# A change to a kernel

A Trainium2 kernel in raw Bass. Each change is traced through the code before it is run; then its result is given, and at the end why.

## The inputs

From the reference program:

~~~python
D_MODEL = 1024
BATCH = 1
SEQ = 512
DEPTH = 1
N_MEM = 256
D_MIX = D_MODEL
D_HYENA = D_MIX // 2
HYENA_GROUPS = 8
HYENA_ORDER = 2
D_MLSTM = D_MIX - D_HYENA
MLSTM_HEADS = 4
MLSTM_HEAD_DIM = D_MLSTM // MLSTM_HEADS
MLSTM_CHUNK = 64
FILTER_BANDS = 16
FILTER_EMB = 1 + 2 * FILTER_BANDS
FILTER_HIDDEN = 64
FILTER_DIRS = 2
FILTER_CH = HYENA_ORDER * FILTER_DIRS * D_HYENA
FILTER_OUT_SCALE = 0.05
DECAY_TARGET = 1e-2
SHORT_DECAY_PCT = 0.3
LONG_DECAY_PCT = 1.5
XATTN_HEADS = 4
XATTN_HEAD_DIM = D_MODEL // XATTN_HEADS
D_FF = 4 * D_MODEL
EPS = 1e-6
HY_COLS = (HYENA_ORDER + 1) * D_HYENA
ML_QK_COLS = 2 * D_MLSTM
ML_GATE_COLS = 4 * MLSTM_HEADS
D_IN_PROJ = HY_COLS + ML_QK_COLS + 2 * D_MLSTM + ML_GATE_COLS
CHUNK = 64
CONV_WIDTH = D_MODEL
CONV_GROUPS = 16
CONV_K = 3
LRU_WIDTH = D_MODEL
LRU_HEADS = 16
LRU_HEAD_DIM = LRU_WIDTH // LRU_HEADS
LRU_CONV_K = 4
LRU_C = 8.0
D_FF_2 = ((-(-8 * D_MODEL // 3)) + 255) // 256 * 256
RMS_EPS = 1e-6
def setup_inputs(seed=0):
    out = dict(first_inputs(seed))
    for name, value in second_inputs(seed + 1).items():
        if name != "x":
            out[name + "_2"] = value
    return out
def setup_inputs(seed=0):
    import zlib
    import numpy as np
    out = dict(_drawn_inputs(seed))
    spreads = {}
    factors = {'hy_filt_freq1': 8.0,
     'hy_filt_freq2': 8.0,
     'hy_norm_g': 4.124,
     'ml_conv_b': 4.245,
     'ml_norm_g': 3.862,
     'norm_x_g': 8.0,
     'norm_mem_g': 8.0,
     'norm_ff_g': 2.793,
     'lru_ba_2': 24.096,
     'lru_bx_2': 8.0,
     'gate_bias_2': 8.0,
     'ln2_g_2': 4.804}
    for name, (base, spread) in spreads.items():
        noise = np.random.default_rng([zlib.crc32(name.encode()), seed]).standard_normal(out[name].shape)
        drawn = base * np.exp(spread * noise) if base else spread * noise
        out[name] = jnp.asarray(drawn.astype(out[name].dtype))
    for name, factor in factors.items():
        out[name] = (out[name] * factor).astype(out[name].dtype)
    return out
~~~

## The kernel

This version passes the check below. Parts that the changes do not touch are left out, as marked.

~~~python
import math
from contextlib import ExitStack
import numpy as np
import concourse.bass as bass
from concourse import mybir
F32 = mybir.dt.float32
F32R = mybir.dt.float32r
ALU = mybir.AluOpType
ACT = mybir.ActivationFunctionType
AX = mybir.AxisListType
P = 128
T = 512
TT = T // P
HALF = T // 2
D = 1024
KT = D // P
MEM = 256
EPS = 1e-6
RING = 4
STRIP = 8 * P
N_VO, N_SPEC, N_GATE, N_QK, N_Z, N_HY = 8, 3, 1, 8, 12, 4
N_KV, N_SQ, N_FF, N_IN, N_MG, N_FFN = 16, 8, 64, 48, 32, 68
S_VO = 0
S_SPEC = S_VO + N_VO
S_GATE = S_SPEC + N_SPEC
S_QK = S_GATE + N_GATE
S_Z = S_QK + N_QK
S_HY = S_Z + N_Z
S_WOUT = S_HY + 2 * N_HY + N_KV
S_WQ = S_WOUT + N_SQ
S_XO = S_WQ + N_SQ
S_FF = S_XO + N_SQ
S_IN = S_FF + N_FF
S_MG = S_IN + N_IN
# ... lines 35 to 44 stand in the diff
E_WOUT = E_Z + N_Z
E_WQ = E_WOUT + N_SQ
E_XO = E_WQ + N_SQ
E_FF = E_XO + N_SQ
# ... lines 49 to 54 left out
STEPS = 4 * 2 * TT
BLOCKS = N_Z * KT
# ... lines 57 to 72 left out
def blocks_after(step):
    return BLOCKS_FIRST + (BLOCKS - BLOCKS_FIRST) * (step + 1) // STEPS
def first_step(blocks):
    return next(n for n in range(STEPS) if blocks_after(n) >= blocks)
class Chain:
    def __init__(self, eng, sem):
        self.eng, self.sem, self.n, self.off = eng, sem, 0, 0
    def add(self, ins):
        ins.then_inc(self.sem, 1)
        self.n += 1
    def sync(self):
        self.eng.wait_ge(self.sem, self.off + self.n)
# ... lines 85 to 102 left out
def build(nc, A, out):
    ctx = ExitStack()
    with ctx:
        def at(name, cols, offset, dt=F32):
            return nc.alloc_sbuf_tensor_at("m_" + name, [P, cols], dt, offset=SBUF0 + offset)
        def sem(name):
            return ctx.enter_context(nc.semaphore(name))
# ... lines 110 to 135 left out
        HB = at("HB", 2 * T, 184 * KB + 128)
# ... lines 137 to 153 left out
        ZH = at("ZH", TT * T, 136 * KB + 128, F32R)
        ZL = at("ZL", TT * T, 144 * KB + 128, F32R)
        QH = [at("QH0", 4 * T, 96 * KB, F32R), at("QH1", 4 * T, 128 * KB, F32R)]
        sq_y = at("sq_y", 2 * T, 72 * KB)
        QL = at("QL", 8 * T, 32 * KB, F32R)
        skip = at("skip", 2 * T, 120 * KB)
        qs = at("qs", 4 * T, 64 * KB)
        x_res = at("x_res", KT * T, 136 * KB + 128)
        ftmp = at("ftmp", 2 * T, 188 * KB + 128)
# ... lines 163 to 198 left out
        s0 = at("s0", T, small + 9760)
        s1 = at("s1", T, small + 11808)
# ... lines 201 to 208 left out
        ps = ctx.enter_context(nc.psum_tensor("ps", [P, 8, T], F32))
        def tile(buf, k):
            return buf[:, k * T:(k + 1) * T]
# ... lines 212 to 220 left out
        def f(ap):
            return ap.bitcast(F32)
# ... lines 223 to 253 left out
        z_used = sem("z_used")
        kv_out = sem("kv_out")
# ... lines 256 to 280 left out
        z_turned = sem("z_turned")
        z_kept = sem("z_kept")
# ... lines 283 to 298 left out
        m_sums = sem("m_sums")
        n_inv = sem("n_inv")
        n_root = sem("n_root")
        y_ready = sem("y_ready")
# ... lines 303 to 308 stand in the diff
        z_high = sem("z_high")
        z_ready = sem("z_ready")
        freq = sem("freq")
        q_sum = sem("q_sum")
        q_hi = sem("q_hi")
        p_ready = sem("p_ready")
        p_last = sem("p_last")
        sq_in = sem("sq_in")
        sq_out = sem("sq_out")
        mix_hi = sem("mix_hi")
        i_used = sem("i_used")
        i_even = sem("i_even")
# ... lines 321 to 362 left out
        def tokens_of(part):
            return slice(part * HALF, (part + 1) * HALF)
# ... lines 365 to 368 left out
        def causal(n):
            d, j = n // TT % 2, n % TT
            return slice(0, (j + 1) * P) if d else slice(j * P, T)
        def weights(n, tt=None):
            d, j, r = n // TT % 2, n % TT, causal(n)
            at0 = P * (10 + j * (j + 1) // 2) if d else P * (TT * j - j * (j - 1) // 2)
            if tt is None:
                return W[:, at0:at0 + r.stop - r.start]
# ... lines 377 to 382 stand in the diff
            def load(n, slot):
                sp.dma_start(raw[:, slot * STRIP:(slot + 1) * STRIP], A["strips"][n]).then_inc(landed[slot], 16)
            def x_pair(i):
# ... lines 386 to 397 left out
            full, rest = divmod(N_STRIPS - RING, RING)
# ... lines 399 to 414 left out
        def _(pool):
            def low(slot):
                for part in range(2):
                    c = slice(slot * STRIP + part * (STRIP // 2), slot * STRIP + (part + 1) * (STRIP // 2))
                    nc.gpsimd.tensor_tensor(w_lo[:, c], raw[:, c], f(w_hi[:, c]), ALU.subtract).then_inc(lo_ready, 1)
            def lows(first, end):
                full, rest = divmod(end - first, RING)
                if full:
                    with pool.Fori(0, full) as i:
                        for u in range(RING):
                            pool.wait_ge(hi_ready, i * RING + (first + u + 1))
                            low((first + u) % RING)
                for n in range(end - rest, end):
                    pool.wait_ge(hi_ready, n + 1)
                    low(n % RING)
            def product_low(o, j):
                pool.wait_ge(q_hi, o * TT + j + 1)
                b = (j % 2) * 2
                nc.gpsimd.tensor_tensor(QL[:, 2 * j * T:(2 * j + 2) * T], qs[:, b * T:(b + 2) * T],
                                        f(QH[j // 2][:, b * T:(b + 2) * T]), ALU.subtract).then_inc(p_ready, 1)
            for part in range(2):
# ... lines 436 to 454 stand in the diff
                c = slice(slot * STRIP + k * P, slot * STRIP + (k + 1) * P)
                pe.matmul(dst, w_hi[:, c], xh, start=first, stop=False)
                pe.matmul(dst, w_hi[:, c], xl, start=False, stop=False)
                return pe.matmul(dst, w_lo[:, c], xh, start=False, stop=last)
            def strip(n, slot, bank, xh, xl, kt=KT, taken=None, needs=None, counts=None, width=T):
# ... lines 460 to 464 left out
                for k in range(kt):
                    if counts is not None:
                        pe.wait_ge(counts[0], counts[1] + (k + 1))
                    mm = three(ps[:, bank, 0:width], slot, k, xh[:, k * width:(k + 1) * width],
# ... lines 469 to 479 left out
            def unit(q):
# ... lines 481 to 485 left out
                elif q == 1:
                    pe.wait_ge(c_inv, 1)
                elif q == 4:
# ... lines 489 to 500 left out
            def vo_strip(n, units):
# ... lines 502 to 504 left out
                for step in range(2 * TT):
# ... lines 506 to 513 left out
                    a = slice(k * T + tt * P, k * T + (tt + 1) * P)
                    c = slice(slot * STRIP + kk * T, slot * STRIP + (kk + 1) * T)
# ... lines 516 to 546 left out
            for s in range(5):
                n, odd = S_SPEC + s // 2, s in (2, 3)
# ... lines 549 to 554 left out
                for part in ((0, 1), (1, 0), (0, 1), (0, 1), (0,))[s]:
# ... lines 556 to 568 left out
                    if s == 0 and part == 0:
                        pe.wait_ge(vo_kept, N_VO)
                        pe.wait_ge(mem_sum, 1)
                        pe.matmul(ps[:, 4, 0:MEM], ones, s0[:, 0:MEM], start=True, stop=True).then_inc(norm_all, 1)
# ... lines 573 to 583 left out
            def z_turn(m):
                pe.wait_ge(z_conv, m + 1)
                if m:
                    pe.wait_ge(z_kept, m)
                else:
                    pe.wait_ge(vo_kept, N_VO)
                transposed(4, 0).then_inc(z_turned, 1)
            def blocks(first, end):
                for b in range(first, end):
# ... lines 593 to 599 left out
                    mm = three(ps[:, 3 - m % 2, :], n % RING, k, tile(XH, k), tile(XL, k), k == 0, k == KT - 1)
# ... lines 601 to 625 left out
            def outputs(unit):
                hd, d = divmod(unit, 2)
                pe.wait_ge(m_w, TT * (unit + 1))
                if unit:
                    pe.wait_ge(m_outused, unit)
                else:
                    pe.wait_ge(g_colsv, 1)
                for tt in range(TT):
                    js = range(tt, TT) if d else range(tt + 1)
                    for j in js:
                        v = (hd * TT + j) * (P + 1)
                        mm = pe.matmul(ps[:, 6 + tt // 2, (tt % 2) * 256:(tt % 2) * 256 + P + 1],
                                       weights(unit * TT + j, tt), VX[:, v:v + P + 1],
                                       start=(j == js[0]), stop=(j == js[-1]))
                mm.then_inc(m_out, 1)
            row(0)
            pe.wait_ge(evac, E_Z)
            for n in range(STEPS):
# ... lines 644 to 648 left out
                if n % TT == TT - 1 and n < STEPS - 1:
                    row(n // TT + 1)
                blocks(BLOCKS_FIRST if n == 0 else blocks_after(n - 1), blocks_after(n))
                if n == 0:
                    z_turn(0)
                if n % TT == 0 and n:
                    outputs(n // TT - 1)
            outputs(7)
            def back(first, count0, qs=range(4)):
                for q in qs:
# ... lines 659 to 662 left out
                        c = (first + q) * T + tt * P
                        mm = pe.transpose(ps[:, b, tt * P:(tt + 1) * P], TM[:, c:c + P], ident)
                    mm.then_inc(y_back, 1)
# ... lines 666 to 676 stand in the diff
                    mm = three(ps[:, K_BANKS[i], 0:MEM], n % RING, k, NH[:, c], NL[:, c],
                               k == 0, k == KT - 1)
                mm.then_inc(pe_done, 1)
            def values(i):
                n, b = V_STRIPS[i], i // 4 * 2
                pe.wait_ge(lo_ready, (n + 1) * 2)
                if i % 4 == 0:
                    pe.wait_ge(z_used, 10 + i // 4 * 6)
                for mt in range(2):
                    for kk in range(2):
                        k = i % 4 * 2 + kk
                        a = slice(k * MEM + mt * P, k * MEM + (mt + 1) * P)
                        c = slice(n % RING * STRIP + kk * T, n % RING * STRIP + (kk + 1) * T)
                        pe.matmul(ps[:, b + mt, :], NH[:, a], w_hi[:, c], start=(k == 0), stop=False)
                        pe.matmul(ps[:, b + mt, :], NL[:, a], w_hi[:, c], start=False, stop=False)
                        mm = pe.matmul(ps[:, b + mt, :], NH[:, a], w_lo[:, c], start=False, stop=(k == KT - 1))
                mm.then_inc(pe_done, 1)
            def forward(o, j):
                n = HY_STRIPS[o][j // 2]
                pe.wait_ge(lo_ready, (n + 1) * 2)
                for part in range(2):
# ... lines 698 to 702 left out
                    if used is not None:
                        pe.wait_ge(z_used, used)
                    half = (part + j // 2) % 2
                    for k in range(2):
                        mm = three(ps[:, b, :], n % RING, (j % 2) * 4 + part * 2 + k,
                                   tile(ZH, k * 2 + half), tile(ZL, k * 2 + half), k == 0, k == 1)
                    mm.then_inc(pe_done if part and j % 2 else freq, 1)
            def inverse(o, j):
                n = HY_STRIPS[o][2 + j // 2]
                pe.wait_ge(lo_ready, (n + 1) * 2)
# ... lines 713 to 743 stand in the diff
            keys(3)
            inverse(0, TT - 1)
            for i in range(4, KT):
                keys(i)
            pe.wait_ge(z_ready, 6)
            pe.wait_ge(kv_out, KT - 1)
# ... lines 750 to 769 stand in the diff
                for k in ks:
                    mm = three(ps[:, u % 4, :], (S_WOUT + u) % RING, k, tile(XH, k), tile(XL if k >= 4 else YM, k),
                               k == 4, k == 3)
                return mm
            for u in range(4):
                pe.wait_ge(lo_ready, (S_WOUT + u + 1) * 2)
                if u % 2 == 0:
                    pe.wait_ge(kv_out, KT + 2 + u)
# ... lines 778 to 826 left out
            def attended_out(u, ks):
                if ks[0] == 0:
# ... lines 829 to 831 left out
                    elif u < 4:
# ... lines 833 to 973 left out
        def _(act):
            def high(n, slot, count):
                act.wait_ge(landed[slot], count * 16)
                c = slice(slot * STRIP, (slot + 1) * STRIP)
                act.activation(w_hi[:, c], raw[:, c], ACT.Copy).then_inc(hi_ready, 1)
            def ahead(n):
                m = n + 3
                if m < N_STRIPS:
                    high(m, m % RING, m // RING + 1)
# ... lines 983 to 985 left out
            def root(n, dst=rstd):
                act.wait_ge(norm_inv, n + 1)
                c = slice(0, MEM if n == 0 else T)
                act.activation(dst[:, c], s0[:, c], ACT.Sqrt).then_inc(norm_rstd, 1)
# ... lines 990 to 993 left out
            def tiles_out(r, s, e, gain, dh, first=0, second=None):
                for u in range(KT):
# ... lines 996 to 998 left out
                    if dh is not None:
                        act.activation(tile(dh, u), tile(h, u), ACT.Copy, scale=gain(u)).then_inc(x_high, 1)
                    if u >= 2:
                        act.wait_ge(summed, 8 * r + u - 1)
                    act.activation((s0, s1)[u % 2][:], tile(h, u), ACT.Square).then_inc(squared, 1)
# ... lines 1004 to 1010 left out
            act.activation(misc[64:P, 72:73], hid[64:P, 0:1], ACT.Copy).then_inc(achain, 1)
            def x_highs(i):
                act.wait_ge(ld_x[i], 16)
                for k in (2 * i, 2 * i + 1):
                    act.activation(tile(XH, k), tile(x_in, k), ACT.Copy, scale=col("mix_g", k)).then_inc(f_xh, 1)
# ... lines 1016 to 1018 left out
            def unit_high(q):
                act.wait_ge(f_fold, q + 1)
                act.activation(tap_pair(0, q), (evens_, odds)[q % 2][q // 2 % 2][:], ACT.Copy).then_inc(f_hi, 1)
            act.wait_ge(landed[0], 16)
            for part in range(2):
                c = slice(part * T, (part + 1) * T)
                act.activation(w_hi[:, c], raw[:, c], ACT.Copy).then_inc(hi_first, 1)
            act.wait_ge(hi_first, 2)
            act.sem_inc(hi_ready, 1)
# ... lines 1028 to 1049 left out
            act.activation(hneg[:, 1:T], hid[:, 1:T], ACT.Copy, scale=col("sgn")).then_inc(f_neg, 1)
# ... lines 1051 to 1082 left out
            def spectrum(s):
# ... lines 1084 to 1094 left out
                for part in range(2 if s < 4 else 1):
                    for o in range(2):
                        dst = HB[:, o * T:(o + 1) * T] if s == 4 else tile((Hc, Hs)[part], o * TT + s)
                        ins = act.activation(dst, ps[:, (s % 2) * 4 + part * 2 + o, :], ACT.Copy)
# ... lines 1099 to 1102 left out
            def memory_highs(first, end):
                for k in range(first, end):
                    c = slice(k * MEM, (k + 1) * MEM)
                    act.wait_ge(mem_n, k + 1)
                    act.activation(NH[:, c], memf[:, c], ACT.Copy).then_inc(mem_high, 1)
            spectrum(0)
            act.wait_ge(norm_inv, 1)
            act.activation(s1[:, MEM:2 * MEM], s0[:, MEM:2 * MEM], ACT.Sqrt).then_inc(norm_rstd, 1)
# ... lines 1111 to 1120 left out
            act.sem_inc(qk_free, 2)
# ... lines 1122 to 1133 left out
            for u in range(1, N_QK):
# ... lines 1135 to 1137 left out
                if u == 3:
                    act.wait_ge(g_rows, 1)
                    act.activation(gE[0:4, :], gE[0:4, :], ACT.Exp, scale=-1.0).then_inc(g_em, 1)
                    act.activation(gMH[0:4, :], gM[0:4, :], ACT.Copy).then_inc(g_high, 1)
                    act.wait_ge(ld_sel, 16)
                    act.activation(sel_r[0:4, :], sel[0:4, :], ACT.Copy).then_inc(g_high, 1)
            def keep(m):
                act.wait_ge(z_turned, m + 1)
                act.activation(tile(TM, m), ps[:, 4, :], ACT.Copy).then_inc(z_kept, 1)
            def out_squares(hd):
                act.wait_ge(m_o, hd + 1)
                squared = tile(QK, hd) if hd < 2 else tile(sq_y, hd - 2)
                for tt in range(TT):
                    c = slice((12 + hd) * T + tt * P, (12 + hd) * T + (tt + 1) * P)
                    act.activation(squared[:, tt * P:(tt + 1) * P], TM[:, c], ACT.Square,
                                   accum_out=sums[:, hd * TT + tt:hd * TT + tt + 1]).then_inc(m_sums, 1)
            ahead(S_Z)
            ahead(S_Z + 1)
            ahead(S_Z + 2)
            def z_highs(o, k):
# ... lines 1158 to 1164 stand in the diff
            def z_high_of(i):
                act.wait_ge(z_two, 4)
                k, half = divmod(i, 2)
                act.activation(tile(ZH, i).rearrange("p (j c) -> p j c", c=P), tview(0, k + 2 * half), ACT.Copy
                               ).then_inc(z_high, 1)
            def behind(n):
                if n == 1:
                    keep(0)
                for m in range(1, N_Z):
                    if m > 2 and first_step(m * KT + 1) == n - 3:
                        ahead(S_Z + m)
                    if m < N_Z - 2 and first_step(m * KT + 16) == n - 4:
                        keep(m)
                if n > 2 * TT and n % (2 * TT) == 7 and n < STEPS - 1:
                    out_squares(n // (2 * TT) - 1)
                if n == STEPS - 5:
                    act.wait_ge(m_sums, 2 * TT)
                    z_highs(0, 0)
                elif n == STEPS - 3:
                    z_high_of(2)
            act.wait_ge(g_colsv, 1)
            for n in range(STEPS):
# ... lines 1187 to 1194 left out
            for n in range(STEPS, STEPS + 4):
                behind(n)
            def keys_out(i):
                act.wait_ge(pe_done, K_STRIPS[i] + 1)
                act.activation(K[:, i * MEM:(i + 1) * MEM], ps[:, K_BANKS[i], 0:MEM], ACT.Copy
                               ).then_inc(kv_out, 1)
            def values_out(side):
                act.wait_ge(pe_done, V_STRIPS[4 * side + 3] + 1)
                for mt in range(2):
                    act.activation(V[:, mt * D + side * T:mt * D + (side + 1) * T], ps[:, 2 * side + mt, :], ACT.Copy
                                   ).then_inc(kv_out, 1)
            act.wait_ge(m_w, STEPS)
# ... lines 1207 to 1240 stand in the diff
            keys_out(3)
            act.wait_ge(n_inv, 1)
            act.activation(misc[:, 0:16], misc[:, 16:32], ACT.Sqrt).then_inc(n_root, 1)
# ... lines 1244 to 1251 stand in the diff
            keys_out(6)
            ahead(S_HY + 10)
            keys_out(7)
            ahead(S_HY + 11)
            def scaled(hd):
                for tt in range(TT):
                    c = slice((12 + hd) * T + tt * P, (12 + hd) * T + (tt + 1) * P)
                    r = misc[:, hd * TT + tt:hd * TT + tt + 1]
# ... lines 1260 to 1286 stand in the diff
                               ).then_inc(mix_hi, 1)
            act.wait_ge(n_inv, 2)
            act.activation(misc[:, 0:32], misc[:, 32:64], ACT.Sqrt).then_inc(n_root, 1)
            mlstm_high(0)
            mlstm_high(1)
            ahead(S_HY + 21)
            mlstm_high(2)
            mlstm_high(3)
            ahead(S_HY + 22)
            ahead(S_HY + 23)
            values_out(1)
            ahead(S_WOUT)
            for q in range(4):
                act.wait_ge(y_back, 4 + q + 1)
                b = 6 + q % 2
                act.activation(XH[:, q * T:q * T + HALF], ps[:, b, 0:HALF], ACT.Copy, scale=col("hy_g", q)
                               ).then_inc(achain, 1)
                act.activation(XH[:, q * T + HALF:(q + 1) * T], ps[:, b, T - 1:HALF - 1:-1], ACT.Copy,
# ... lines 1305 to 1317 left out
            def turned_copy(hd):
# ... lines 1319 to 1321 left out
                c = slice(hd % 2 * 2 * T, (hd % 2 * 2 + 2) * T)
                act.activation(PT[:, c], ps[:, 2:4, :].rearrange("p a b -> p (a b)"), ACT.Copy).then_inc(s_tcopy, 1)
# ... lines 1324 to 1344 left out
            def lru_turn(mt):
# ... lines 1346 to 1356 left out
                act.activation(uH[:], t2[1][:], ACT.Copy).then_inc(u_high, 1)
                act.wait_ge(a_in, mt + 1)
                act.activation(atap[:], pA[:, 2:T + 2], ACT.Copy, scale=col("ca2", mt)).then_inc(a_tap, 1)
                ahead(n + 3)
                act.wait_ge(a_full, mt + 1)
                act.activation(tile(AH, mt), yA[:], ACT.Copy).then_inc(a_high, 1)
# ... lines 1363 to 1375 left out
                act.activation(l_root[:], s0[:], ACT.Sqrt).then_inc(lru_r, 1)
# ... lines 1377 to 1380 left out
            with act.Fori(0, KT) as m:
                for u in range(4):
                    ahead_in(m, 4, S_MG + u)
                    if u % 2 == 0:
                        act.wait_ge(mg_in, m * 2 + (u // 2 + 1))
                        act.activation((s0, s1)[u // 2][:], (s0, s1)[u // 2][:], ACT.Sigmoid).then_inc(mg_sig, 1)
# ... lines 1387 to 1401 left out
            for u in range(KT - 1):
# ... lines 1403 to 1407 left out
                act.activation((s0, s1)[u % 2][:], tile(h, u), ACT.Square).then_inc(squared, 1)
            act.activation(misc[:, 16:17], ones[:, 0:1], ACT.Sqrt).then_inc(achain, 1)
            act.wait_ge(summed, 32 + KT - 2)
            def half_square(part):
                act.wait_ge(half_sum, part + 1)
                act.activation(s1[:, tokens_of(part)], last_half(part), ACT.Square).then_inc(half_sq, 1)
# ... lines 1414 to 1426 left out
        def _(dve):
            ch = Chain(dve, dchain)
            def split(dh, dl, src, scale, done, n_done=1):
                ch.add(dve.tensor_scalar(dh, src, scale, None, ALU.mult))
                ch.sync()
                dve.scalar_tensor_tensor(dl, src, scale, f(dh), ALU.mult, ALU.subtract).then_inc(done, 1)
            def norm_start(n):
# ... lines 1434 to 1436 left out
                dve.reciprocal(s0[:], s1[:]).then_inc(norm_inv, 1)
# ... lines 1438 to 1467 left out
            def x_low(k):
                dve.wait_ge(f_xh, k + 1)
                dve.scalar_tensor_tensor(tile(XL, k), tile(x_in, k), col("mix_g", k), f(tile(XH, k)),
                                         ALU.mult, ALU.subtract).then_inc(x_ready, 1)
# ... lines 1472 to 1483 left out
            def folded(pair):
# ... lines 1485 to 1487 left out
                odd = odds[pair % 2]
                dve.tensor_tensor(evens_[pair % 2][:], sd_a[:], odd[:], ALU.add).then_inc(f_fold, 1)
                dve.wait_ge(f_fold, 2 * pair + 1)
                dve.tensor_tensor(odd[:], sd_a[:], odd[:], ALU.subtract).then_inc(f_fold, 1)
# ... lines 1492 to 1529 left out
            dve.tensor_scalar(s1[:, 0:MEM], ps[:, 4, 0:MEM], 1.0 / D, EPS, ALU.mult, ALU.add).then_inc(n_read, 1)
# ... lines 1531 to 1533 left out
            dve.reciprocal(s0[:, MEM:2 * MEM], s1[:, 0:MEM]).then_inc(norm_inv, 1)
# ... lines 1535 to 1540 left out
            for k in range(KT):
                c = slice(k * MEM, (k + 1) * MEM)
                dve.wait_ge(mem_high, k + 1)
                dve.tensor_tensor(NL[:, c], memf[:, c], f(NH[:, c]), ALU.subtract).then_inc(mem_ready, 1)
# ... lines 1545 to 1573 left out
            dve.sem_inc(gain_two, 1)
# ... lines 1575 to 1629 left out
            for u in range(1, N_QK):
                qk_convolved(u)
                if u == 4:
                    dve.wait_ge(g_high, 1)
                    dve.tensor_tensor(gML[g, :], gM[g, :], f(gMH[g, :]), ALU.subtract).then_inc(g_low, 1)
            def z_convolved(m):
# ... lines 1636 to 1645 left out
                if m:
                    dve.wait_ge(z_turned, m)
# ... lines 1648 to 1657 left out
            def weigh(n):
# ... lines 1659 to 1661 left out
                c = slice(j * P, (j + 1) * P)
# ... lines 1663 to 1669 left out
            def outputs(unit):
                hd, d = divmod(unit, 2)
                dve.wait_ge(m_out, unit + 1)
                num = ps[:, 6:8, :].rearrange("p a (b c) -> p (a b) c", b=2)
                den, inv = misc[:, 64:68], misc[:, 72:76]
                raw_den = num[:, :, P:P + 1].rearrange("p a c -> p (a c)")
                ch.sync()
                ch.add(dve.tensor_tensor(den, raw_den, misc[:, 32 + d * 16 + hd:48 + d * 16:4], ALU.max))
                ch.sync()
                ch.add(dve.scalar_tensor_tensor(den, raw_den, -1.0, den, ALU.mult, ALU.max))
                ch.sync()
                ch.add(dve.reciprocal(inv, den))
                ch.sync()
                if d == 0:
                    r = inv.rearrange("p (a c) -> p a c", c=1).to_broadcast([P, TT, P])
                    ins = dve.tensor_tensor(acc[:].rearrange("p (a c) -> p a c", a=TT), num[:, :, 0:P], r, ALU.mult)
                else:
                    for tt in range(TT):
                        c = slice(tt * P, (tt + 1) * P)
                        ins = dve.scalar_tensor_tensor(acc[:, c], num[:, tt, 0:P], misc[:, 72 + tt:73 + tt], acc[:, c],
                                                       ALU.mult, ALU.add)
                        if tt < TT - 1:
                            ch.add(ins)
                ins.then_inc(m_outused, 1)
                ch.sync()
                dve.wait_ge(m_outused, unit + 1)
                if d == 0:
                    return
                dve.wait_ge(vo_kept, 4 + hd + 1)
                o = tile(TM, 12 + hd)
                dve.tensor_tensor(o, o, acc[:], ALU.mult).then_inc(m_o, 1)
                dve.wait_ge(m_o, hd + 1)
            def two_sum(first, k, done, kept):
                dve.wait_ge(z_kept, kept)
                dve.tensor_tensor(tview(first, k), tview(first, k), tview(first, 2 + k), ALU.add).then_inc(done, 1)
            def two_difference(first, k, done):
                dve.wait_ge(done, k + 1)
                dve.scalar_tensor_tensor(tview(first, 2 + k), tview(first, 2 + k), -2.0, tview(first, k),
                                         ALU.mult, ALU.add).then_inc(done, 1)
            def v3(ap):
                return ap.rearrange("p (j c) -> p j c", c=P)
            def z_lows_of(first, count):
                for i in range(first, first + count):
                    dve.wait_ge(z_high, i + 1)
                    k, half = divmod(i, 2)
                    dve.tensor_tensor(v3(tile(ZL, i)), tview(0, k + 2 * half), v3(f(tile(ZH, i))), ALU.subtract
                                      ).then_inc(z_ready, 1)
            for n in range(STEPS):
                weigh(n)
                if n % TT == 1 and n > TT:
                    outputs(n // TT - 1)
                if n in (18, 19):
                    two_sum(0, n - 18, z_two, 4)
                elif n in (20, 22):
# ... lines 1724 to 1742 stand in the diff
                ch.add(dve.tensor_scalar(misc[:, 16:32], sums[:], 1.0 / P, EPS, ALU.mult, ALU.add))
                ch.sync()
                dve.reciprocal(misc[:, 16:32], misc[:, 16:32]).then_inc(n_inv, 1)
            def mlstm_lows(qs_):
                for q in qs_:
                    dve.wait_ge(y_back, q + 1)
# ... lines 1749 to 1814 stand in the diff
                        dve.wait_ge(sq_out, n + 1)
                        ch.add(dve.tensor_reduce(misc[:, tt * 8:(tt + 1) * 8],
                                                 tile(qs, tt).rearrange("p (a c) -> p a c", a=8), AX.X, ALU.add))
                if o == 0:
                    z_lows(0)
                    z_lows(1)
                    dve.wait_ge(z_ready, 6)
# ... lines 1822 to 1827 left out
            for tt in range(TT):
                r = misc[:, tt * 8:(tt + 1) * 8].rearrange("p (j g c) -> p j g c", j=4, c=1).to_broadcast([P, 4, 2, 64])
                zg = tview(0, tt).rearrange("p j (g c) -> p j g c", g=2)
# ... lines 1831 to 1835 left out
            for q in range(4):
# ... lines 1837 to 1839 left out
                for at0, src in ((0, ps[:, b, 0:HALF]), (HALF, ps[:, b, T - 1:HALF - 1:-1])):
                    c = slice(q * T + at0, q * T + at0 + HALF)
                    ins = dve.scalar_tensor_tensor(YM[:, c], src, col("hy_g", q), f(XH[:, c]), ALU.mult, ALU.subtract)
# ... lines 1843 to 1846 left out
            def add_square(r, u):
                dve.wait_ge(squared, 8 * r + u + 1)
                x = (s0, s1)[u % 2]
# ... lines 1850 to 1854 left out
            def residual(r, first_s, first_e, gain, dh, dl, src=h, banks=(0, 1, 2, 3)):
                ch.sync()
                for u in range(KT):
# ... lines 1858 to 1861 left out
                    dve.scalar_tensor_tensor(tile(dl, u), tile(h, u), gain(u), f(tile(dh, u)), ALU.mult, ALU.subtract
# ... lines 1863 to 1865 left out
                dve.sem_inc(norm_sum, 1)
# ... lines 1867 to 1941 left out
            for u in range(KT):
# ... lines 1943 to 1947 left out
                dve.scalar_tensor_tensor(tile(XL, u), tile(h, u), col("gain2", u), f(tile(XH, u)),
                                         ALU.mult, ALU.subtract).then_inc(x_ready, 1)
# ... lines 1950 to 1958 left out
            dve.sem_inc(norm_sum, 1)
# ... lines 1960 to 1965 left out
            dve.reciprocal(s0[:], acc[:]).then_inc(norm_inv, 1)
# ... lines 1967 to 1973 left out
            for mt in range(KT):
# ... lines 1975 to 1989 left out
                dve.tensor_tensor(uL[:], t2[1][:], f(uH[:]), ALU.subtract).then_inc(u_pair, 1)
# ... lines 1991 to 1994 left out
                dve.sem_inc(in_free[2], 1)
# ... lines 1996 to 2009 left out
                dve.tensor_tensor(tile(AL, mt), yA[:], f(tile(AH, mt)), ALU.subtract).then_inc(a_ready, 1)
# ... lines 2011 to 2016 left out
                dve.scalar_tensor_tensor(s0[:], a_sq[:], 1.0, t2[10][:], ALU.add, ALU.mult).then_inc(lru_q, 1)
# ... lines 2018 to 2028 left out
            with ch.loop(KT, 3) as mt:
                for u in range(4):
                    buf = (s0, s1)[u // 2]
                    dve.wait_ge(pe_done, mt * 4 + (S_MG + u + 1))
                    if u % 2 == 0:
                        dve.tensor_tensor(buf[:], ps[:, u, :], rstd[:], ALU.mult).then_inc(evac, 1)
# ... lines 2035 to 2037 left out
                    else:
                        dve.wait_ge(mg_sig, mt * 2 + (u // 2 + 1))
                        dve.tensor_tensor((e0, e1)[u // 2][:], ps[:, u, :], buf[:], ALU.mult).then_inc(evac, 1)
# ... lines 2041 to 2048 left out
                dve.sem_inc(mg_ready, 1)
# ... lines 2050 to 2052 left out
            for size in FFN_CHUNKS:
                with ch.loop(size // 2, 4) as i:
                    for u in range(4):
# ... lines 2056 to 2059 left out
                        dve.tensor_tensor(s0[:], ps[:, u, :], rstd[:], ALU.mult).then_inc(evac, 1)
# ... lines 2061 to 2116 left out
def _tables():
# ... lines 2118 to 2131 left out
    inverse = (z_cos.T * weight, z_sin.T * weight)
# ... lines 2133 to 2137 left out
    order = [[blk(part, t_, j) for j in pair for part in (z_cos, z_sin) for t_ in range(2)] for pair in ((0, 1), (2, 3))]
    order += [[blk(part, j, t_) for j in pair for part in inverse for t_ in range(2)] for pair in ((0, 1), (2, 3))]
    pack = lambda strips: np.stack([np.concatenate(s, axis=1) for s in strips]).astype(np.float32)
    spec, order = pack(spec), pack(order)
# ... lines 2142 to 2151 left out
def kernel(**inputs):
# ... lines 2153 to 2156 left out
    spec, order, feat, decay = _tables()
# ... lines 2158 to 2171 left out
    keys = strips(x["xa_wk"])
# ... lines 2173 to 2190 left out
    both = np.stack([gate, up], axis=1)
# ... lines 2192 to 2252 left out
~~~

## The check

Each version is built for the chip and then run in the instruction-level simulator with its race detector on. The run must end, and the outputs must be finite and agree with the reference within bounds. A version can fail by a data race, a semaphore race, a deadlock, NaN or inf, wrong values, a read of memory that it has not written, or a refusal by the build. The simulator fills memory that was never written with NaN and refuses most reads of bytes that still belong to an earlier tile. The race detector takes semaphore waits and drains, with what follows from them, as order. Queue order serves between TensorE's matmuls and transposes, except in the row-tile case below; on another engine it does not order a compute instruction's write after an earlier compute instruction's read, whatever the distance. It also counts as data races, when nothing orders them, two engines on one PSUM bank and 32-partition quadrant, reads included; two matmuls from different row tiles of one tiling mode into one bank and quadrant; and two Pool instructions in which different Q7 cores both read or both write the same 16 partitions, the cores being counted from each operand's start partition. A wait on an engine's compute instruction covers its earlier compute instructions. Most reads of SBUF or PSUM bytes last written under another tensor's name are refused, padding included.

## Change 1, to the kernel above

~~~diff
--- before.py
+++ after.py
@@ -35,10 +35,10 @@
 S_WO2 = S_MG + N_MG
 S_FFN = S_WO2 + N_SQ
 N_STRIPS = S_FFN + N_FFN
-HY_STRIPS = tuple(tuple(S_HY + n for n in order) for order in ((1, 4, 5, 7), (12, 16, 17, 18)))
+HY_STRIPS = tuple(tuple(S_HY + n for n in order) for order in ((1, 4, 5, 7), (12, 17, 16, 19)))
 K_STRIPS = tuple(S_HY + n for n in (0, 2, 3, 6, 8, 9, 10, 11))
-V_STRIPS = tuple(S_HY + n for n in (13, 14, 15, 19, 20, 21, 22, 23))
-K_BANKS = (3, 3, 3, 3, 1, 3, 1, 3)
+V_STRIPS = tuple(S_HY + n for n in (13, 14, 15, 18, 20, 21, 22, 23))
+K_BANKS = (3, 3, 4, 3, 1, 3, 1, 3)
 E_GATE = 0
 E_QK = E_GATE + N_GATE
 E_Z = E_QK + N_QK
@@ -303,6 +303,8 @@
         y_scaled = sem("y_scaled")
         gates_two = sem("gates_two")
         z_two = sem("z_two")
+        q_last = sem("q_last")
+        last_banks = ((2, 0), (2, 3))
         y_back = sem("y_back")
         mixed = sem("mixed")
         z_sum = sem("z_sum")
@@ -377,6 +379,8 @@
             return W[:, at0 + tt * P - r.start:at0 + (tt + 1) * P - r.start]
         def tview(first, tt):
             return TM[:, first * T:(first + 4) * T].rearrange("p (j t c) -> p j t c", j=4, t=TT)[:, :, tt, :]
+        def freq_of(o, j, part):
+            return o * 6 + (1, 3, 4, 6)[j] + part
         block = ctx.enter_context(nc.Block())
         @block.sync
         def _(sp):
@@ -436,19 +440,19 @@
                 pool.wait_ge(hi_first, part + 1)
                 c = slice(part * T, (part + 1) * T)
                 nc.gpsimd.tensor_tensor(w_lo[:, c], raw[:, c], f(w_hi[:, c]), ALU.subtract).then_inc(lo_ready, 1)
-            lows(1, S_HY + 5)
+            lows(1, S_HY + 4)
             product_low(0, 0)
-            lows(S_HY + 5, S_HY + 6)
+            lows(S_HY + 4, S_HY + 6)
             product_low(0, 1)
-            lows(S_HY + 6, S_HY + 7)
+            lows(S_HY + 6, S_HY + 8)
             product_low(0, 2)
-            lows(S_HY + 7, S_HY + 16)
+            lows(S_HY + 8, S_HY + 16)
             product_low(1, 0)
             lows(S_HY + 16, S_HY + 18)
             product_low(1, 1)
-            lows(S_HY + 18, S_HY + 19)
+            lows(S_HY + 18, S_HY + 20)
             product_low(1, 2)
-            lows(S_HY + 19, N_STRIPS)
+            lows(S_HY + 20, N_STRIPS)
         @block.tensor
         def _(pe):
             def three(dst, slot, k, xh, xl, first, last):
@@ -666,11 +670,13 @@
             def keys(i):
                 n = K_STRIPS[i]
                 pe.wait_ge(lo_ready, (n + 1) * 2)
-                if 1 <= i < 4:
-                    pe.wait_ge(kv_out, i)
+                if i == 1:
+                    pe.wait_ge(kv_out, 1)
+                elif i == 2:
+                    pe.wait_ge(z_kept, N_Z)
                 elif i == 4:
                     pe.wait_ge(z_used, 6)
-                elif i:
+                elif i >= 3:
                     pe.wait_ge(kv_out, i - 1)
                 for k in range(KT):
                     c = slice(k * MEM, (k + 1) * MEM)
@@ -713,31 +719,31 @@
                 if j < TT - 1:
                     pe.wait_ge(p_ready, o * (TT - 1) + j + 1)
                 else:
-                    pe.wait_ge(p_last, o + 1)
+                    pe.wait_ge(p_last, 2 * (o + 1))
                 if j == 0:
                     if o:
-                        pe.wait_ge(i_used, TT)
+                        pe.wait_ge(z_ready, 6)
                     else:
                         pe.wait_ge(m_outused, 8)
-                        pe.wait_ge(z_kept, N_Z)
+                        pe.wait_ge(kv_out, 3)
                 for part in range(2):
                     half = (part + j // 2) % 2
                     for k in range(2):
-                        mm = three(ps[:, 4 + half * 2 + k, :], n % RING, (j % 2) * 4 + part * 2 + k,
+                        mm = three(ps[:, 4 + 2 * k + half, :], n % RING, (j % 2) * 4 + part * 2 + k,
                                    tile(QH[j // 2], (j % 2) * 2 + part), tile(QL, 2 * j + part), j == 0, j == 3)
                 if j % 2:
                     mm.then_inc(pe_done, 1)
             pe.wait_ge(z_ready, 4)
             pe.wait_ge(m_w, STEPS)
             forward(0, 0)
-            z_turn(N_Z - 1)
             pe.wait_ge(evac, E_WOUT)
             pe.wait_ge(mem_ready, KT)
             keys(0)
+            z_turn(N_Z - 1)
             forward(0, 1)
             keys(1)
+            keys(2)
             forward(0, 2)
-            keys(2)
             forward(0, 3)
             for j in range(TT - 1):
                 inverse(0, j)
@@ -750,20 +756,22 @@
             forward(1, 0)
             pe.wait_ge(kv_out, KT)
             forward(1, 1)
-            values(0)
-            values(1)
+            for i in range(3):
+                values(i)
+            inverse(1, 0)
             forward(1, 2)
-            values(2)
+            inverse(1, 1)
             forward(1, 3)
-            for j in range(TT):
-                inverse(1, j)
-            for i in range(3, KT):
+            inverse(1, 2)
+            values(3)
+            inverse(1, 3)
+            for i in range(4, KT):
                 values(i)
-                if i == 4:
+                if i == 5:
                     pe.wait_ge(y_scaled, 16)
-                    pe.wait_ge(i_used, 2 * TT)
+                    pe.wait_ge(sq_in, TT)
                     back(12, 0, (0, 1))
-                elif i == 5:
+                elif i == 6:
                     back(12, 0, (2, 3))
             pe.wait_ge(mixed, 4)
             def wout_part(u, ks):
@@ -1158,7 +1166,8 @@
                 c = slice(2 * k * T, (2 * k + 2) * T)
                 if o:
                     act.wait_ge(z_sum, k + 1)
-                    act.activation(ZH[:, c], qs[:, c], ACT.Copy).then_inc(z_high, 1)
+                    act.activation(ZH[:, c].rearrange("p (a c) -> p a c", a=2), ps[:, 4 + 2 * k:6 + 2 * k, :], ACT.Copy
+                                   ).then_inc(z_high, 1)
                 else:
                     for half in range(2):
                         z_high_of(2 * k + half)
@@ -1207,34 +1216,38 @@
             z_high_of(3)
             keep(N_Z - 2)
             ahead(S_HY)
-            keep(N_Z - 1)
             def product_high(o, j):
                 act.wait_ge(q_sum, o * TT + j + 1)
                 if o == 0 and j == 0:
                     act.wait_ge(z_ready, 4)
                 b = (j % 2) * 2
-                act.activation(QH[j // 2][:, b * T:(b + 2) * T], qs[:, b * T:(b + 2) * T], ACT.Copy
-                               ).then_inc(q_hi, 1)
+                if j < TT - 1:
+                    act.activation(QH[j // 2][:, b * T:(b + 2) * T], qs[:, b * T:(b + 2) * T], ACT.Copy
+                                   ).then_inc(q_hi, 1)
+                    return
+                for part in range(2):
+                    act.activation(tile(QH[1], 2 + part), ps[:, last_banks[o][part], :], ACT.Copy).then_inc(q_last, 1)
             def evens():
                 act.wait_ge(pe_done, HY_STRIPS[1][3] + 1)
                 for k in range(2):
-                    act.activation(tile(ftmp, k), ps[:, 4 + k, :], ACT.Copy).then_inc(i_even, 1)
+                    act.activation(tile(ftmp, k), ps[:, 4 + 2 * k, :], ACT.Copy).then_inc(i_even, 1)
             def squares_out(k):
                 for tt in (k, 2 + k):
                     act.wait_ge(sq_in, 2 * k + tt // 2 + 1)
                     act.activation(tile(qs, tt), tview(0, tt), ACT.Square).then_inc(sq_out, 1)
             keys_out(0)
+            keep(N_Z - 1)
+            product_high(0, 0)
             ahead(S_HY + 1)
-            product_high(0, 0)
             keys_out(1)
             ahead(S_HY + 2)
             product_high(0, 1)
+            keys_out(2)
             ahead(S_HY + 3)
             out_squares(2)
-            keys_out(2)
             out_squares(3)
+            ahead(S_HY + 4)
             product_high(0, 2)
-            ahead(S_HY + 4)
             ahead(S_HY + 5)
             product_high(0, 3)
             ahead(S_HY + 6)
@@ -1244,8 +1257,8 @@
             act.wait_ge(n_root, 1)
             ahead(S_HY + 7)
             keys_out(4)
+            ahead(S_HY + 8)
             z_highs(1, 0)
-            ahead(S_HY + 8)
             keys_out(5)
             ahead(S_HY + 9)
             z_highs(1, 1)
@@ -1260,27 +1273,27 @@
                     act.activation(TM[:, c], TM[:, c], ACT.Copy, scale=r).then_inc(y_scaled, 1)
             scaled(0)
             ahead(S_HY + 12)
+            ahead(S_HY + 13)
             product_high(1, 0)
-            ahead(S_HY + 13)
-            scaled(1)
             ahead(S_HY + 14)
             product_high(1, 1)
             ahead(S_HY + 15)
+            scaled(1)
+            ahead(S_HY + 16)
             scaled(2)
             product_high(1, 2)
+            ahead(S_HY + 17)
             scaled(3)
-            ahead(S_HY + 16)
-            ahead(S_HY + 17)
+            ahead(S_HY + 18)
             product_high(1, 3)
             act.dma_start(x_res[:].rearrange("p (k t) -> p k t", k=KT), A["x"].rearrange("k p t -> p k t")
                           ).then_inc(ld_h, 16)
-            ahead(S_HY + 18)
+            values_out(0)
             evens()
             ahead(S_HY + 19)
             squares_out(0)
+            ahead(S_HY + 20)
             squares_out(1)
-            values_out(0)
-            ahead(S_HY + 20)
             def mlstm_high(q):
                 act.wait_ge(y_back, q + 1)
                 act.activation(tile(XH, 4 + q), ps[:, 6 + q % 2, :], ACT.Copy, scale=col("ml_g", q)
@@ -1724,19 +1737,15 @@
                     two_difference(0, (n - 20) // 2, z_two)
                 elif n == STEPS - 4:
                     z_lows_of(0, 2)
-                elif n == STEPS - 2:
-                    z_lows_of(2, 1)
-                    two_sum(4, 0, gates_two, 8)
                 for m in range(1, N_Z):
                     if m < N_Z - 1 and min(first_step((m + 1) * KT) + 1, STEPS - 1) == n:
                         z_convolved(m)
             def z_lows(k):
                 dve.wait_ge(z_high, 4 + k + 1)
-                c = slice(2 * k * T, (2 * k + 2) * T)
-                dve.tensor_tensor(ZL[:, c], qs[:, c], f(ZH[:, c]), ALU.subtract).then_inc(z_ready, 1)
-            z_lows_of(3, 1)
+                high, low = (buf[:, 2 * k * T:(2 * k + 2) * T].rearrange("p (a c) -> p a c", a=2) for buf in (ZH, ZL))
+                dve.tensor_tensor(low, ps[:, 4 + 2 * k:6 + 2 * k, :], f(high), ALU.subtract).then_inc(z_ready, 1)
+            z_lows_of(2, 2)
             z_convolved(N_Z - 1)
-            outputs(7)
             def mlstm_sums():
                 ch.sync()
                 dve.wait_ge(m_sums, 4 * TT)
@@ -1749,66 +1758,79 @@
                     dve.wait_ge(mix_hi, q + 1)
                     dve.scalar_tensor_tensor(tile(XL, 4 + q), ps[:, 6 + q % 2, :], col("ml_g", q), f(tile(XH, 4 + q)),
                                              ALU.mult, ALU.subtract).then_inc(mixed, 1)
-            dve.wait_ge(z_turned, N_Z)
-            ta, tb = ftmp[:, 0:T], ftmp[:, T:2 * T]
+            ta = s0[:]
             for o in range(2):
                 for j in range(TT):
                     banks = ((0, 1), (2, 3), (2, 3), (2, 3))[j] if o else ((0, 1), (2, 5), (0, 1), (2, 0))[j]
                     zc, zs = ps[:, banks[0], :], ps[:, banks[1], :]
                     hc, hs = tile(Hc, o * TT + j), tile(Hs, o * TT + j)
-                    dve.wait_ge(freq, o * 6 + (1, 3, 4, 6)[j])
-                    ch.add(dve.tensor_tensor(s0[:], zc, hc, ALU.mult))
-                    dve.tensor_tensor(ta, zc, hs, ALU.mult).then_inc(z_used, 1)
+                    dve.wait_ge(freq, freq_of(o, j, 0))
+                    ch.add(dve.tensor_tensor(ta, zc, hs, ALU.mult))
+                    ch.sync()
+                    ch.add(dve.tensor_tensor(zc, zc, hc, ALU.mult))
                     if j % 2:
                         dve.wait_ge(pe_done, HY_STRIPS[o][j // 2] + 1)
                     else:
-                        dve.wait_ge(freq, o * 6 + (2, 0, 5)[j])
+                        dve.wait_ge(freq, freq_of(o, j, 1))
                     ch.add(dve.tensor_tensor(s1[:], zs, hs, ALU.mult))
-                    dve.tensor_tensor(tb, zs, tile(HB, o) if j == 0 else hc, ALU.mult).then_inc(z_used, 1)
                     ch.sync()
-                    dve.wait_ge(z_used, (o * TT + j + 1) * 2)
+                    ch.add(dve.tensor_tensor(zs, zs, tile(HB, o) if j == 0 else hc, ALU.mult))
                     if j >= 2:
                         dve.wait_ge(p_ready, o * (TT - 1) + j - 1)
                     elif o and j == 0:
                         dve.wait_ge(p_ready, TT - 1)
                     b = (j % 2) * 2
-                    ch.add(dve.tensor_tensor(tile(qs, b), s0[:], s1[:], ALU.subtract))
+                    q_c, q_s = (tile(qs, b), tile(qs, b + 1)) if j < TT - 1 else (zc, zs)
                     ch.sync()
-                    dve.tensor_tensor(tile(qs, b + 1), ta, tb, ALU.add).then_inc(q_sum, 1)
+                    ch.add(dve.tensor_tensor(q_c, zc, s1[:], ALU.subtract))
+                    if j == TT - 1:
+                        ch.sync()
+                    dve.tensor_tensor(q_s, zs, ta, ALU.add).then_inc(q_sum, 1)
+                    ch.sync()
                     dve.wait_ge(q_sum, o * TT + j + 1)
-                    if o == 0 and j == 3:
-                        mlstm_sums()
-                dve.wait_ge(q_hi, (o + 1) * TT)
-                c = slice(2 * (TT - 1) * T, 2 * TT * T)
-                dve.tensor_tensor(QL[:, c], qs[:, 2 * T:4 * T], f(QH[1][:, 2 * T:4 * T]), ALU.subtract).then_inc(p_last, 1)
-                dve.wait_ge(p_last, o + 1)
+                    if j < TT - 1:
+                        dve.sem_inc(z_used, 2)
+                    if o == 0 and j == 0:
+                        outputs(7)
+                    elif o == 0 and j == 1:
+                        two_sum(4, 0, gates_two, 8)
+                        two_sum(4, 1, gates_two, 8)
+                for part in range(2):
+                    dve.wait_ge(q_last, 2 * o + part + 1)
+                    dve.tensor_tensor(tile(QL, 6 + part), ps[:, last_banks[o][part], :], f(tile(QH[1], 2 + part)),
+                                      ALU.subtract).then_inc(p_last, 1)
+                dve.wait_ge(p_last, 2 * (o + 1))
+                dve.sem_inc(z_used, 2)
                 dve.wait_ge(p_ready, (o + 1) * (TT - 1))
                 if o == 0:
-                    two_sum(4, 1, gates_two, 8)
+                    mlstm_sums()
                     two_difference(4, 0, gates_two)
                     two_difference(4, 1, gates_two)
+                    dve.wait_ge(gates_two, 4)
                 dve.wait_ge(pe_done, HY_STRIPS[o][3] + 1)
                 for k in range(2):
+                    even, odd = ps[:, 4 + 2 * k, :], ps[:, 5 + 2 * k, :]
                     ch.sync()
                     if o == 0:
-                        dve.wait_ge(gates_two, 4)
                         both, diff = tview(4, k), tview(4, 2 + k)
-                        ch.add(dve.tensor_tensor(v3(s0[:]), v3(ps[:, 4 + k, :]), both, ALU.mult))
-                        ch.add(dve.tensor_tensor(v3(s1[:]), v3(ps[:, 6 + k, :]), diff, ALU.mult))
-                        dve.tensor_tensor(v3(ta), v3(ps[:, 4 + k, :]), diff, ALU.mult).then_inc(i_used, 1)
-                        dve.tensor_tensor(v3(tb), v3(ps[:, 6 + k, :]), both, ALU.mult).then_inc(i_used, 1)
+                        ch.add(dve.tensor_tensor(v3(s0[:]), v3(even), diff, ALU.mult))
+                        ch.add(dve.tensor_tensor(v3(s1[:]), v3(odd), diff, ALU.mult))
                         ch.sync()
-                        dve.wait_ge(i_used, 2 * k + 2)
-                        ch.add(dve.tensor_tensor(tile(qs, 2 * k), s0[:], s1[:], ALU.add))
-                        dve.tensor_tensor(tile(qs, 2 * k + 1), ta, tb, ALU.add).then_inc(z_sum, 1)
+                        ch.add(dve.tensor_tensor(v3(even), v3(even), both, ALU.mult))
+                        ch.add(dve.tensor_tensor(v3(odd), v3(odd), both, ALU.mult))
+                        ch.sync()
+                        ch.add(dve.tensor_tensor(even, even, s1[:], ALU.add))
+                        ch.sync()
+                        dve.tensor_tensor(odd, odd, s0[:], ALU.add).then_inc(z_sum, 1)
                         dve.wait_ge(z_sum, k + 1)
                         continue
                     dve.wait_ge(i_even, k + 1)
-                    for x, op in ((s0, ALU.add), (s1, ALU.subtract)):
-                        dve.tensor_tensor(x[:], tile(ftmp, k), ps[:, 6 + k, :], op).then_inc(i_used, 1)
-                    dve.wait_ge(i_used, TT + 2 * k + 2)
-                    for tt, x in ((k, s0), (2 + k, s1)):
-                        dve.tensor_tensor(tview(0, tt), v3(x[:]), tview(8, tt), ALU.mult).then_inc(sq_in, 1)
+                    ch.add(dve.tensor_tensor(even, tile(ftmp, k), odd, ALU.add))
+                    ch.sync()
+                    ch.add(dve.tensor_tensor(odd, tile(ftmp, k), odd, ALU.subtract))
+                    ch.sync()
+                    for tt, x in ((k, even), (2 + k, odd)):
+                        dve.tensor_tensor(tview(0, tt), v3(x), tview(8, tt), ALU.mult).then_inc(sq_in, 1)
                     dve.wait_ge(sq_in, 2 * k + 2)
                 if o:
                     for n, tt in enumerate((0, 2, 1, 3)):
~~~

### Trace

1. Hunks in order.
- Constants: `HY_STRIPS[1]` becomes (12, 17, 16, 19). V index 3 moves from strip 19 to strip 18. `K_BANKS[2]` becomes 4.
- New semaphore `q_last`, tuple `last_banks`, helper `freq_of`.
- Pool: `lows` ranges are recut around the six `product_low` calls.
- PE `keys`: the waits for i = 1, 2, 3 change.
- PE `inverse`: `p_last` goes to 2 per order, z_ready 6 replaces i_used, kv_out 3 replaces z_kept, and the bank map becomes 4 + 2k + half.
- PE order: z_turn and keys(2) move, and order 1 interleaves inverse with forward.
- ACT: `z_highs(1,k)` reads PSUM. `product_high` splits j = 3 off to `q_last`. evens uses banks 4 and 6. keep and the aheads move.
- DVE: outputs(7) and the two_sums move, products are formed in place in PSUM, `z_used` comes from sem_inc, and the inverse results stay in PSUM.

2. Does `pe_done` still count strips in index order? Offsets from S_HY, order 0: keys(0)=0, forward(0,1)=1, keys(1)=2, keys(2)=3, forward(0,3)=4, inverse(0,1)=5, keys(3)=6, inverse(0,3)=7. Order 1: forward(1,1)=12, values 13, 14, 15, inverse(1,1)=16, forward(1,3)=17, values(3)=18, inverse(1,3)=19. The sequence is monotone and matches the new constants.

3. Key banks. keys(1) uses bank 3 after kv_out 1. keys(2) uses bank 4, which z_turn last wrote; `pe.wait_ge(z_kept, N_Z)` follows `keep(N_Z - 1)`. keys(3) uses bank 3 and waits for kv_out 2, the evacuation of keys(1). keys(4) uses bank 1 at z_used 6, after j = 2. inverse(0,0) writes bank 4 after `kv_out, 3`. These close.

4. Is bank 5 free when inverse(0,0) writes it? DVE reads and writes it at j = 1 and adds 2 to `z_used` after q_sum 2. forward(0,3) precedes the inverse and reuses bank 2 from the same j, but its `used` value is on left-out lines. No fault is shown there.

5. outputs(7) now runs after j = 0 of order 0. inverse(0,0) still waits for `m_outused, 8` before touching banks 6 and 7. ACT's out_squares(3) needs m_o 4, which outputs(7) supplies. DVE's j = 0 needs only forward(0,0), so there is no cycle here.

6. Operand legality. `dve.tensor_tensor(zc, zc, hc, ALU.mult)`, `even + s1` and `odd + s0` each take one PSUM input and write fp32. The Trainium skill's PSUM page allows VectorE at most one PSUM tensor input; `tview`, `ftmp`, `s0` and `s1` are SBUF. Legal.

7. `z_ready` reaches 2 from z_lows_of(0,2), 4 from z_lows_of(2,2), and 6 from z_lows(0) and z_lows(1). inverse(1,0) waits for 6, so ACT and DVE have finished reading banks 4 to 7. Closed.

8. The product semaphores, with TT = 4. ACT now does:
`if j < TT - 1:` ... `.then_inc(q_hi, 1)` then `return`; for j = 3, `.then_inc(q_last, 1)` twice.
So `q_hi` gains 3 per order: 3 after order 0 and 6 after order 1. The reader `product_low`, printed in the kernel, lies between the hunks at old lines 377 and 436 and is unchanged:
`pool.wait_ge(q_hi, o * TT + j + 1)`.
Do its thresholds still match?
Order 0: it waits for 1, 2, 3. All are met by product_high(0,0), (0,1), (0,2).
Order 1: it waits for 5, 6, 7, while product_high(1,0), (1,1), (1,2) raise the count to 4, 5, 6.

9. Following order 1.
product_low(1,0) waits for 5, which comes from product_high(1,1). PE runs forward(1,1) before inverse(1,0), and DVE's j = 1 has no p_ready wait, so q_sum 6 arrives and `q_hi` becomes 5. This is late but released; p_ready becomes 4.
Next, inverse(1,0) passes at p_ready 4 and forward(1,2) runs on strip 17, whose low part is in `lows(S_HY + 16, S_HY + 18)` ahead of product_low(1,1). DVE's j = 2 needs p_ready 4, which is present. product_high(1,2) makes `q_hi` 6, product_low(1,1) proceeds, and p_ready becomes 5.
Then `lows(S_HY + 18, S_HY + 20)` finishes: strips 18 and 19 are converted by ahead(15) and ahead(16), both before product_high(1,2).
product_low(1,2) waits for `q_hi >= 7`. The only printed increment sits in `product_high` under j < 3. Its calls are (0,0) to (0,2) and (1,0) to (1,2), six increments. Threshold 7 has no source.

10. Could a left-out line add to `q_hi`? In the passing version the count was 4 per order, and the removed `dve.wait_ge(q_hi, (o + 1) * TT)` and Pool's formula both fit exactly that. The diff adds no other increment, so the total is 6.

11. Who else stops? inverse(1,2) on PE waits for `p_ready, o * (TT - 1) + j + 1` = 6, which only product_low(1,2) gives. DVE finishes j = 3 (it needs p_ready 5), performs both p_last subtractions, then blocks at `dve.wait_ge(p_ready, (o + 1) * (TT - 1))` = 6. ACT passes product_high(1,3) and blocks in values_out(0), since values(3) follows inverse(1,2) on PE. Pool itself holds every later `lows`. All four stop.

12. Is another fault met earlier? In order 0, `QL` parts 6 and 7 are written by DVE after q_last 1 and 2, and PE's inverse(0,3) waits for p_last 2. The late thresholds in order 1 only delay product_low; qs slot b = 0 is not rewritten by j = 2 until p_ready 4. No race shows there. `last_banks` (2,0) is kept from a new writer by `z_ready` 6, raised after p_last, and values(4) waits for 16.

13. Weighing. Nothing printed fails before order 1's third product. There Pool waits for 7 on a semaphore that stops at 6, on every schedule, and PE, DVE and ACT wait behind it. The unseen `used` values in `forward` are a lesser doubt. Forecast: the run hangs at product_low(1,2).

Verdict before the run: it deadlocks (chance of passing: 3 in 100).

### Result

The version deadlocked.

~~~text
DeadlockException: Deadlock detected!
simulate(): machine quiescent with 53 timeline(s) still parked — deadlock:
  core 0 I-2032: parked on SemWait { wait: SyncWait { sync_type: semaphore, id: 198, ant_name: Some("p_ready"), wait_mode: sem_ge_imm, wait_value: Some(6), wait_reg: None }, receive_overhead_ns: 29 }
  core 0 I-2050: parked on DeviceAc
~~~

## Trying a fix

Steps 8 to 11 found this: the message, cut after I-2050, shows `p_ready` awaited at 6, which only `product_low(1, 2)` supplies, and that waits for `q_hi` 7 of 6. The threshold must count TT - 1 products per order.

~~~diff
--- before.py
+++ after.py
@@ -433,5 +433,5 @@
                     low(n % RING)
             def product_low(o, j):
-                pool.wait_ge(q_hi, o * TT + j + 1)
+                pool.wait_ge(q_hi, o * (TT - 1) + j + 1)
                 b = (j % 2) * 2
                 nc.gpsimd.tensor_tensor(QL[:, 2 * j * T:(2 * j + 2) * T], qs[:, b * T:(b + 2) * T],
~~~

Order 1 now waits for 4, 5 and 6, the counts its own three `product_high` calls give, so `p_ready` reaches 6 and PE, DVE and ACT go on. `QL` is rewritten only after the strip that ends order 0, through `q_sum` 5. The risk is a fault that the hang hid: the left-out `used` values in `forward`, or the banks and squares at the end of order 1. The printed orders there close, so a pass is likelier. Chance of passing: 85 in 100.

The patched version passed the check.

The pass confirms that the new threshold frees the third product of order 1 and that the simulator finds no second fault behind it; it says nothing of a chip, where the patched version was not run. The patch cures the fault, adds no order and gives up no part of the change. An extra `q_hi` increment by ACT at j = 3 would fit the old formula, but was not tried.

## Why change 1 failed

A wait is released only if the increments of its semaphore add up to at least its threshold; this follows from the `wait_ge` and `then_inc` lines themselves. Before the change `product_high` raised `q_hi` for j = 3 too, so the stride of TT matched four increments per order. A chip would hang as well (not run): the Trainium skill's page on debugging hangs lists unsatisfiable semaphore waits as a cause.

The trace in hindsight. Steps 8 to 11 decided it, and they hold.

One statement is false and one is misplaced. Step 1 says that the `keys` waits for i = 1, 2, 3 change, but for i = 1 it is `kv_out` 1 before and after; only those for i = 2 and 3 differ. Step 12 sets "values(4) waits for 16" beside the protection of `last_banks` (2,0). The printed line is `pe.wait_ge(z_used, 10 + i // 4 * 6)`, which gives 16 for i = 4, but (2,0) belongs to order 0; values(4) guards order 1's (2,3). Whether `forward` also waits on `z_used` for these banks stands on left-out lines, but the printed lines protect (2,0) by themselves: before forward(1,0) PE stands at `pe.wait_ge(z_ready, 6)`, and DVE brings that count to 6 in `z_lows(1)`, after its `p_last` subtractions.

Step 4 left open the `used` values, which stand on left-out lines. The patched version, which changes only the wait, passed, so the simulator raised no second fault there.

To carry over. When a change moves some increments of a counting semaphore to another one, recompute every wait on the old semaphore, including those on engines whose functions the diff does not touch, for the last loop trip as well as the first.
